# A change to a kernel

A Trainium2 kernel in raw Bass. Each change is traced through the code before it is run; then its result is given, and at the end why.

## The inputs

From the reference program:

~~~python
D_MODEL = 1024
BATCH = 1
SEQ = 1024
DEPTH = 1
DEC_BATCH = 8
DEC_SEQ = 4
PAST_LEN = 4096
PAGE_SIZE = 128
N_HEADS = 8
QK_NOPE = 64
QK_ROPE = 32
V_DIM = 64
Q_LORA = 384
KV_LORA = 256
CONV_DIM = 512
CONV_WIDTH = 31
D_FF = 2816
N_MEM = 256
MEM_HEADS = 4
MEM_HEAD_DIM = D_MODEL // MEM_HEADS
ROPE_BASE = 10000.0
EPS = 1e-6
QUERY_BLOCK = 128
NEG_INF = -1e30
ATTN_SCALE = (QK_NOPE + QK_ROPE) ** -0.5
MEM_SCALE = MEM_HEAD_DIM ** -0.5
D_IN = Q_LORA + KV_LORA + QK_ROPE + 2 * CONV_DIM
D_MIX = N_HEADS * V_DIM + CONV_DIM
kernel_name = 'hymba_mla_conformer_macaron_decoder_step'
~~~

The reference program's inputs, by name, type and shape:

~~~text
x_prompt: float32 [1, 1024, 1024]
x_sample: float32 [8, 4, 1024]
mem_prompt: float32 [1, 256, 1024]
cache_kv_latent: float32 [1, 320, 128, 256]
cache_k_rope: float32 [1, 320, 128, 32]
state_conv: float32 [1, 8, 30, 512]
cache_mem_k: float32 [1, 8, 256, 4, 256]
cache_mem_v: float32 [1, 8, 256, 4, 256]
page_table: int32 [8, 32]
ffn1_norm: float32 [1, 1024]
ffn1_w_gate: float32 [1, 1024, 2816]
ffn1_w_up: float32 [1, 1024, 2816]
ffn1_w_down: float32 [1, 2816, 1024]
mix_norm: float32 [1, 1024]
w_in: float32 [1, 1024, 1696]
q_norm: float32 [1, 384]
w_q_up: float32 [1, 384, 768]
kv_norm: float32 [1, 256]
w_k_up: float32 [1, 256, 8, 64]
w_v_up: float32 [1, 256, 8, 64]
conv_w: float32 [1, 31, 512]
conv_b: float32 [1, 512]
conv_ln_g: float32 [1, 512]
conv_ln_b: float32 [1, 512]
w_out: float32 [1, 1024, 1024]
cross_norm: float32 [1, 1024]
mem_norm: float32 [1, 1024]
w_cq: float32 [1, 1024, 1024]
w_mk: float32 [1, 1024, 1024]
w_mv: float32 [1, 1024, 1024]
w_co: float32 [1, 1024, 1024]
ffn2_norm: float32 [1, 1024]
ffn2_w_gate: float32 [1, 1024, 2816]
ffn2_w_up: float32 [1, 1024, 2816]
ffn2_w_down: float32 [1, 2816, 1024]
final_norm: float32 [1024]
~~~

## The kernel

This version passes the check below. Parts that the changes do not touch are left out, as marked.

~~~python
from contextlib import ExitStack
import numpy as np
import concourse.bass as bass
from concourse import mybir
F32 = mybir.dt.float32
F32R = mybir.dt.float32r
I32 = mybir.dt.int32
ALU = mybir.AluOpType
ACT = mybir.ActivationFunctionType
AX_X = mybir.AxisListType.X
P = 128
D_MODEL = 1024
SEQ = 1024
DEC_BATCH = 8
DEC_SEQ = 4
PAST_LEN = 4096
PAGE = 128
N_HEADS = 8
QK_NOPE = 64
QK_ROPE = 32
QK = QK_NOPE + QK_ROPE
V_DIM = 64
Q_LORA = 384
KV_LORA = 256
CONV_DIM = 512
CONV_WIDTH = 31
# ... lines 27 to 35 left out
NS = DEC_BATCH * DEC_SEQ
T = SEQ + NS
NTT = 3
TT = T // NTT
KC = D_MODEL // P
QT = SEQ // P
PAST = CONV_WIDTH - 1
# ... lines 43 to 52 left out
US = PAST + SEQ + DEC_BATCH * (PAST + DEC_SEQ)
U_S0 = PAST + SEQ
# ... lines 55 to 66 left out
G_LNG = 57
G_LNB = 61
N_G = 65
C_IDENT = 0
C_ONES = 128
C_CMASK = 256
C_ROT = 384
C_SEL = C_ROT + P
# ... lines 75 to 79 left out
C_SIN = C_COS + T
# ... lines 81 to 87 left out
    half = QK_ROPE // 2
# ... lines 89 to 108 left out
class Steps:
    def __init__(self, eng, sem):
        self.eng, self.sem, self.base, self.n, self.stack = eng, sem, 0, 0, []
    def mark(self, ins):
        ins.then_inc(self.sem, 1)
        self.n += 1
# ... lines 115 to 123 left out
def hybrid_layer(nc, a, o):
    ctx = ExitStack()
    with ctx:
        base0 = -(-nc.sbuf_base // 32) * 32
        limit = nc.sbuf_usable_end
        def at(name, shape, off, dt=F32):
            size = 4
            for s in shape[1:]:
                size *= s
            assert off + size <= limit, (name, off, size, limit)
            return nc.alloc_sbuf_tensor_at(name, shape, dt, offset=off)
        cur = [base0]
        def put(name, shape, dt=F32):
            off = cur[0]
# ... lines 138 to 142 left out
        x_off = cur[0]
# ... lines 144 to 152 left out
        gains = put("gains", [P, N_G])
        conv_w = put("conv_w", [P, 4, CONV_WIDTH])
        epsc = put("epsc", [P, 1])
# ... lines 156 to 159 left out
        c_s = put("c_s", [P, 2, NS])
        c_snat = put("c_snat", [P, KV_LORA])
        kr_s = put("kr_s", [P, NS])
        rest = cur[0]
        ident = const[:, C_IDENT:C_IDENT + P]
        ones = const[:, C_ONES:C_ONES + P]
        h_hi = at("h_hi", [P, KC, T], rest, F32R)
        h_lo = at("h_lo", [P, KC, T], rest + 4 * KC * T, F32R)
        h_end = rest + 8 * KC * T
        GMAX = max(FF_GROUPS)
        g_hi = at("g_hi", [P, GMAX, T], h_end, F32R)
        g_lo = at("g_lo", [P, GMAX, T], h_end + 4 * GMAX * T, F32R)
        tmp_ffn = h_end + 8 * GMAX * T
        x_in = at("x_in", [P, 2, D_MODEL], h_end)
# ... lines 174 to 183 stand in the diff
        nt_ffn = late_tiles("_ffn", tmp_ffn, tmp_ffn + 24 * TT, tmp_ffn + 36 * TT, tmp_ffn + 48 * TT)
        silu_t = at("silu_t", [P, NTT, TT], tmp_ffn)
        gated = at("gated", [P, NTT, TT], tmp_ffn + 12 * TT)
        z = at("z", [P, 6, T], h_end)
        z_end = h_end + 4 * 6 * T
        o_off = (limit - 4 * 9 * 512) // 32 * 32
# ... lines 190 to 202 stand in the diff
        st_in = at("st_in", [120, 2, CONV_DIM], x_off + 4 * 9 * (KV_LORA + QK_ROPE) + 4096)
# ... lines 204 to 220 stand in the diff
        SLOT = 4 * ROW_KEYS * KV_LORA
        kr_off = rest + SLOT
        c_off = [rest] + [kr_off + 8 * ROW_KEYS * QK_ROPE + n * SLOT for n in range(SLOTS - 1)]
        c_nat = [at("c_nat%d" % n, [P, ROW_KEYS, KV_LORA], off) for n, off in enumerate(c_off)]
        kr_nat = at("kr_nat", [P, 2, ROW_KEYS * QK_ROPE], kr_off)
# ... lines 226 to 274 left out
        ps = ctx.enter_context(nc.psum_tensor("ps", [P, 8, 512], F32))
# ... lines 276 to 284 left out
        x_landed = [sem("x_wq_and_ring0"), sem("x_wq_and_ring1")]
# ... lines 286 to 289 left out
        def product(pe, out, slot, c0, m, hi, lo, start, stop, first_of_unit=False):
# ... lines 291 to 295 left out
        gains_in_d, pages_in, aux_landed, rows_done = (
            sem(n) for n in ("gains_landed_and_ring", "pages_in_and_ring", "aux_landed", "rows_done"))
# ... lines 298 to 307 left out
            sem(n) for n in ("u_sig", "u_mul", "st_dve", "krot_mm_and_st_pe", "kr_done", "kvt_pe_krs_mm_and_cst_pe", "kvt_act",
                             "cst_act", "ns_done", "k_mm", "k_act", "v_mm", "v_dve"))
        st_pe, krs_mm, cs_mmx = (krot_mm, NTT), (kvt_pe, QT + 1), (kvt_pe, QT + 2)
# ... lines 311 to 313 left out
        x_moved, ropes_in, wq_split = sem("x_kept_and_back"), sem("ropes_in_and_ring"), sem("wq_split")
# ... lines 315 to 338 left out
        steps = Steps(nc.vector, chain)
# ... lines 340 to 362 left out
        sin = const[0:QK_ROPE, C_SIN:C_SIN + T]
        rot4 = const[:, C_ROT:C_ROT + P]
        rot = const[QK_NOPE:QK, C_ROT + QK_NOPE:C_ROT + QK]
        sel = const[QK_NOPE:QK, C_SEL:C_SEL + QK_ROPE]
        sel4 = const[QK_NOPE:QK, C_SEL:C_SEL + P]
        fold = const[:, C_FOLD:C_FOLD + P]
        ident_r = const[QK_NOPE:QK, C_IDENT + QK_NOPE:C_IDENT + QK]
        un_done = sem("un_done")
        uy_f = uy[:, :, :].rearrange("p a b -> p (a b)")
# ... lines 372 to 397 left out
        xo_hi, xo_lo = ([x[:, 0:4, SEQ:T].rearrange("p (h c) n -> p c h n", c=2) for x in pair]
                        for pair in ((h_hi, hx_hi), (h_lo, hx_lo)))
        norm_ends = [0, 0, 0]
# ... lines 401 to 491 stand in the diff
                                                         Norm.s_hi, Norm.s_lo)
            def __init__(self, g0, nt, hi, lo, early=True, split=True):
                self.g0, self.nt, self.rs, self.hi, self.lo, self.early = g0, nt, nt["rs"], hi, lo, early
                self.of, self.ot = norm_ends[:2]
                norm_ends[0] += KC * NTT
                norm_ends[1] += NTT
                if split:
                    self.splits_follow()
# ... lines 500 to 502 left out
            def split_done(self, tt, k=KC - 1):
                return self.s_lo, self.oh + (NTT * k + tt + 1 if self.early else KC * tt + k + 1)
# ... lines 505 to 545 left out
            def sum(self, pe, tt):
                pe.wait_ge(self.s_acc, self.of + NTT * (KC - 1) + tt + 1 if self.of else KC * (tt + 1))
                if tt >= 2:
                    pe.wait_ge(self.s_rt, self.ot + tt - 1)
                pe.matmul(ps[:, 6 + tt % 2, 0:TT], ones, self.nt["acc"][:, tt, :], start=True, stop=True).then_inc(self.s_ms, KC)
# ... lines 551 to 553 left out
            def root(self, act, tt):
                act.wait_ge(self.s_ms, self.of + KC * (tt + 1))
                if tt >= 2:
                    act.wait_ge(self.s_rs, self.ot + tt - 1)
                act.activation(self.nt["rt"][:, tt % 2, :], ps[:, 6 + tt % 2, 0:TT], ACT.Sqrt, bias=epsc[:, 0:1],
                               scale=1.0 / D_MODEL).then_inc(self.s_rt, 1)
# ... lines 560 to 565 left out
            def low(self, dve, tt, k):
                dve.wait_ge(self.s_hi, self.oh + (NTT * k + tt + 1 if self.early else KC * tt + k + 1))
                dve.scalar_tensor_tensor(
                    out=self.lo(k, tt * TT, TT), in0=x_res[:, k, tt * TT:(tt + 1) * TT],
                    scalar=gains[:, self.g0 + k:self.g0 + k + 1], in1=self.hi(k, tt * TT, TT).bitcast(F32),
                    op0=ALU.mult, op1=ALU.subtract).then_inc(self.s_lo, 1)
# ... lines 572 to 596 left out
            def __init__(self, nth, u0, norm, nxt, wg, wu, wd):
                self.u0, self.wg, self.wu, self.wd = u0, wg, wu, wd
                self.oc, self.od, self.nth = nth * self.CHUNKS, nth * self.DOWNS, nth
                self.norm, self.nxt = norm, nxt
# ... lines 601 to 667 left out
            def act(self, act):
                self.norm.roots(act)
                for r in range(FF_ROUNDS):
                    for gi, (c0, n) in enumerate(FF_SIZES):
                        with act.Fori(0, n) as c:
                            chunk = r * FF_SPAN + c0 + c
                            for tt in range(NTT):
                                act.wait_ge(self.gate_scaled, self.oc + NTT * chunk + tt + NTT + 1)
                                act.activation(silu_t[:, tt, :], silu_t[:, tt, :], ACT.Silu).then_inc(self.silu_done, 1)
                            for tt in range(NTT):
                                act.wait_ge(self.mul_done, self.oc + NTT * chunk + tt + NTT + 1)
                                act.activation(g_hi[:, bass.ds(c, 1), tt * TT:(tt + 1) * TT], gated[:, tt:tt + 1, :],
                                               ACT.Copy).then_inc(self.ghi_done, 1)
                for k in range(KC):
                    value = 2 * NTT + self.od + self.DOWNS - NTT * KC + NTT * k
                    if self.nth == 0:
                        self.nxt.taken_up(act, k, self.x_ready, value)
                        continue
                    for tt in range(NTT):
                        act.wait_ge(self.x_ready, value + tt + 1)
                        self.nxt.square(act, k, tt)
                    for tt in range(NTT):
                        x = x_res[:, k, tt * TT:(tt + 1) * TT]
                        act.wait_ge(self.nxt.s_sq, self.nxt.of + NTT * k + tt + 1)
                        act.activation(x, x, ACT.Copy, scale=gains[:, G_FINAL + k:G_FINAL + k + 1]).then_inc(y_gained[0], 1)
# ... lines 693 to 761 left out
        class OutProjection:
            mm_done, taken = sem("linear_mm"), sem("linear_taken")
            BLOCKS = 2 * KC
            def __init__(self, nth, name, u0, nxt, hi, lo):
                self.nxt, self.u0, self.o, self.hi, self.lo = nxt, u0, nth * NTT * self.BLOCKS, hi, lo
                self.w = a[name][0].rearrange("(k p) f -> p k f", p=P)
# ... lines 768 to 809 left out
            def act(self, act):
                for mb in range(KC):
                    self.nxt.taken_up(act, mb, self.taken, self.o + 2 * NTT + NTT * KC + NTT * mb)
# ... lines 813 to 822 left out
        ffn1_n = LateNorm(G_FFN1, nt_ffn, h_high, h_low, early=False)
        mix_n = LateNorm(G_MIX, nt_ffn, h_high, h_low)
# ... lines 825 to 835 stand in the diff
        fin_n = LateNorm(G_FINAL, nt_ffn, None, None, split=False)
        w_co = OutProjection(1, "w_co", U_CO, ffn2_n, hc_high, hc_low)
        ffn2 = FFN(1, U_FFN2, ffn2_n, fin_n, a["ffn2_w_gate"][0], a["ffn2_w_up"][0], a["ffn2_w_down"][0])
        TOK = [(t * P, P) for t in range(QT)] + [(SEQ, NS)]
# ... lines 840 to 842 left out
        def _(sp):
            sp.dma_start(const[:, :], a["const"]).then_inc(const_in, 16)
            for i, (c0, w) in enumerate(TOK):
                if i >= 2:
                    sp.wait_ge(xt_done, 2 * (i - 1))
                src = a["x_prompt"][0, c0:c0 + w, :] if i < QT else a["x_sample"].rearrange("b t d -> (b t) d")
# ... lines 849 to 866 left out
            for m, cols in enumerate([0, P, 2 * P, 3 * P, 4 * P, KR0]):
                sp.wait_ge(w_split, U_WIN + m - 1)
                sp.dma_start(dst[m % 2], wr[:, :, cols:cols + P]).then_inc(w_landed[m % 2], 16)
                if m == 1:
                    sp.wait_ge(*ffn1.done())
                    sp.dma_start(x_keep, x_res[:, :, :].rearrange("p k t -> p (k t)")).then_inc(x_moved, 16)
            with sp.Fori(0, 4) as j:
# ... lines 874 to 896 stand in the diff
            sp.wait_ge(cs_stored, 16 * CS_DMAS)
            sp.wait_ge(ropes_in, 16 * N_HEADS)
            for r in range(2):
                sp.wait_ge(rope_done, NTT * (r + 1))
                for n in range(4):
                    sp.dma_start(q_all[QK_NOPE:QK, 4 * r + n, :], qr_raw[n * QK_ROPE:(n + 1) * QK_ROPE, r, :]).then_inc(ropes_in, 16)
            sp.wait_ge(v_mm, QT)
            sp.dma_start(wk_raw, a["w_k_up"][0].rearrange("(k p) h d -> p k (h d)", p=P)).then_inc(aux_landed, 16)
            sp.wait_ge(ql_mm, 3)
            sp.dma_start(mem_in[:, :, :], a["mem_prompt"][0].rearrange("(t p) d -> p t d", p=P)).then_inc(aux_landed, 16)
# ... lines 907 to 937 left out
            def ring_load(g):
                b, c = g // 4, g % 4
                src = a["cache_mem_k" if c < 2 else "cache_mem_v"][0, b].rearrange("(t p) h d -> t p (h d)", p=P)[c % 2]
# ... lines 941 to 968 left out
        def _(pool):
# ... lines 970 to 977 left out
            def low_part(m, s, w=1024):
                pool.wait_ge(w_hi_done, 2 * m + s + 1)
                pool.tensor_tensor(w_lo[:, s, 0:w], w_raw[:, s, 0:w], w_hi[:, s, 0:w].bitcast(F32),
                                   ALU.subtract).then_inc(w_split, 1)
            pool.wait_ge(const_in, 16)
            split(0, 0, True)
            split(0, 1, True)
# ... lines 985 to 993 stand in the diff
                pool.wait_ge(wq_landed[k % 2], WQ_LANDED[k % 2] + 16 * (k // 2 + 1))
                raw = raw.rearrange("p (h c) -> p h c", c=QK)
                parts = [(raw[:, :, c0:c1], *(x[:, k, N_HEADS * c0:N_HEADS * c1].rearrange("p (h c) -> p h c", h=N_HEADS)
                                             for x in (wq_hi, wq_lo))) for c0, c1 in ((0, QK_NOPE), (QK_NOPE, QK))]
                for src, hi, _ in parts:
                    pool.tensor_copy(hi, src).then_inc(wq_split, 1)
                for n, (src, hi, lo) in enumerate(parts):
                    pool.wait_ge(wq_split, 4 * k + n + 1)
                    pool.tensor_tensor(lo, src, hi.bitcast(F32), ALU.subtract).then_inc(wq_split, 1)
# ... lines 1003 to 1028 left out
        def _(pe):
# ... lines 1030 to 1048 left out
            def in_unit(m, s):
                pe.wait_ge(w_split, U_WIN + 2 * m + s + 1)
                for tt in range(NTT):
                    pe.wait_ge(z_dve, NTT * (2 * m + s) + tt + 1)
                    for k in range(KC):
                        mm = mix_n.product(pe, ps[:, NTT * s + tt, 0:TT], s, k, tt)
                    mm.then_inc(z_mm, 1)
            for s in range(2):
                in_unit(0, s)
                mix_n.sums_after(pe, s)
            with pe.Fori(1, 3) as m:
# ... lines 1060 to 1066 stand in the diff
                        if s == 0:
                            pe.wait_ge(z_dve, 8 * NTT - 4 + 4 * j + (1, 2, 4)[tt])
                        else:
                            pe.wait_ge(gate_rs, NTT * j + tt + 1)
                        for k in range(KC):
# ... lines 1072 to 1111 stand in the diff
                for k in range(2):
                    mm = product(pe, ps[:, i % 4, :], 0, k * 512 + (i // 2) * P, P,
# ... lines 1114 to 1121 stand in the diff
                for k in range(2):
                    hi, lo = (x[:, k, t * P:(t + 1) * P] for x in (ckv_hi, ckv_lo))
                    w = [x[:, 1, k * 512:(k + 1) * 512] for x in (w_hi, w_lo)]
                    mm = pe.matmul(ps[:, 4 + t % 2, :], hi, w[0], start=(k == 0), stop=False)
# ... lines 1126 to 1130 left out
            pe.wait_ge(*q_n.split_all())
            pe.wait_ge(k_act, 2 * N_HEADS)
            pe.wait_ge(v_dve, QT)
            pe.wait_ge(cs_act, 2)
            pe.wait_ge(wq_split, 12)
            def q_group(i):
                rope, n, tt = QG[i]
# ... lines 1138 to 1144 stand in the diff
                    pe.matmul(out, w[0], hi, start=(k == 0), stop=False)
                    pe.matmul(out, w[0], lo, start=False, stop=False)
                    mm = pe.matmul(out, w[1], hi, start=False, stop=(k == 2))
# ... lines 1148 to 1181 left out
            def values(i):
                t, hs = SETS[i]
                half, first, _ = half_of(i)
# ... lines 1185 to 1545 left out
        def _(act):
            for i, (c0, w) in enumerate(TOK):
                act.wait_ge(xt_done, 2 * i + 1)
                act.activation(x_res[:, 0:4, c0:c0 + w],
                               ps[:, 2 * (i % 2), :].rearrange("p (k n) -> p k n", k=4)[:, :, 0:w],
                               ACT.Copy).then_inc(xt_act, 1)
# ... lines 1552 to 1558 left out
                for k in range(KC):
                    ffn1_n.high(act, tt, k)
# ... lines 1561 to 1588 stand in the diff
                          a["state_conv"][0, :, DEC_SEQ:PAST, :].rearrange("b w c -> b (w c)")).then_inc(cs_stored, 16)
# ... lines 1590 to 1603 stand in the diff
                if rope:
                    act.activation(qr_raw[:, n, cols], ps[:, i % 6, 0:TT], ACT.Copy, scale=ATTN_SCALE).then_inc(q_ev, 1)
                    continue
                if n == 0 and tt == 0:
                    act.wait_ge(kv_stored, 16 * 4)
                    act.wait_ge(cs_stored, 16 * CS_DMAS)
                    act.wait_ge(st_dve, 8)
                    act.wait_ge(ropes_in, 16 * N_HEADS)
# ... lines 1612 to 1614 left out
            def exps(i):
# ... lines 1616 to 1619 left out
                for g in range(len(SETS[i][1])):
                    act.activation(p_t[:, i % 3, g * n:(g + 1) * n], set_scores(i)[:, g, :], ACT.Exp,
                                   bias=neg_max(i)[:, g:g + 1], scale=1.0).then_inc(exp_done, 1)
# ... lines 1623 to 1644 left out
            def d_exp(b, d):
# ... lines 1646 to 1649 left out
                if d < 2:
                    rows, out, src = P, p_soft[:, d * 512:(d + 1) * 512], ps[:, 4 + d, :]
                else:
                    rows, out, src = NS, p_soft[0:NS, 1024:1024 + NS], s_new[:, b, :]
# ... lines 1654 to 1820 left out
        def _(dve):
# ... lines 1822 to 1843 left out
            rs = mix_n.rs
            steps.mark(dve.memset(uy[:, 1:5, 0:PAST], 0.0))
            def z_scaled(m, s, tt):
                dve.wait_ge(z_mm, 2 * NTT * m + NTT * s + tt + 1)
                dve.tensor_tensor(z[:, bass.ds(2 * m + s, 1), tt * TT:(tt + 1) * TT], ps[:, NTT * s + tt:NTT * s + tt + 1, 0:TT],
                                  rs[:, tt:tt + 1, :], ALU.mult).then_inc(z_dve, 1)
# ... lines 1850 to 1854 left out
                    z_scaled(0, s, tt)
            with dve.Fori(1, 3) as m:
# ... lines 1857 to 1875 stand in the diff
                    dve.tensor_tensor(sig_t[:, tt, :], ps[:, NTT + tt, 0:TT], rs[:, tt, :], ALU.mult).then_inc(gate_rs, 1)
# ... lines 1877 to 1912 stand in the diff
            dve.tensor_scalar(rows[:, :], pages[:, :], float(ROWS), const[:, C_ROW:C_ROW + 1], ALU.mult,
                              ALU.add).then_inc(rows_done, 1)
# ... lines 1915 to 2226 left out
def kernel(**inputs):
# ... lines 2228 to 2236 left out
    a["const"] = nc.dram_tensor("in_const", (P, N_C), F32, kind="ExternalInput").ap()
# ... lines 2238 to 2241 left out
~~~

## The check

Each version is built for the chip and then run in the instruction-level simulator with its race detector on. The run must end, and the outputs must be finite and agree with the reference within bounds. A version can fail by a data race, a semaphore race, a deadlock, NaN or inf, wrong values, a read of memory that it has not written, or a refusal by the build. The simulator fills memory that was never written with NaN and refuses most reads of bytes that still belong to an earlier tile.

## Change 1, to the kernel above

~~~diff
--- before.py
+++ after.py
@@ -174,10 +174,6 @@
         vrows = at("vrows", [N_G, P], h_end + 8192)
         cwrows = at("cwrows", [CONV_WIDTH, CONV_DIM], h_end + 8192 + 512)
         y_out = at("y_out", [P, QT + 1, D_MODEL], rest)
-        def norm_tiles(tag, off):
-            sz = 4 * TT
-            return dict(sq=at("sq" + tag, [P, 4, TT], off), xn=at("xn" + tag, [P, 4, TT], off + 4 * sz),
-                        rt=at("rt" + tag, [P, 2, TT], off + 8 * sz), rs=at("rs" + tag, [P, 2, TT], off + 10 * sz))
         def late_tiles(tag, squares, factors, sums, roots):
             return dict(sq=at("sq" + tag, [P, NTT, TT], squares), rs=at("rs" + tag, [P, NTT, TT], factors),
                         acc=at("acc" + tag, [P, NTT, TT], sums), rt=at("rt" + tag, [P, 2, TT], roots))
@@ -190,13 +186,16 @@
         uy_off = o_off - 4 * 5 * US
         uy_off = uy_off // 32 * 32
         o_nat = at("o_nat", [P, QT + 1, N_HEADS * V_DIM], o_off)
-        nt_mix = norm_tiles("_mix", o_off)
+        nt_mix = dict(sq=at("sq_mix", [P, 3, TT], uy_off), rt=at("rt_mix", [P, 2, TT], o_off + 32 * TT), rs=at("rs_mix", [P, 2, TT], o_off + 40 * TT))
         uy = at("uy", [P, 5, US], uy_off)
         assert z_end <= uy_off, (z_end, uy_off)
+        XS = x_off + 4 * 9 * (KV_LORA + QK_ROPE) + 8704 + 4 * T
         cq_hi = at("cq_hi", [P, 3, T], rest, F32R)
-        cq_lo = at("cq_lo", [P, 3, T], rest + 12 * T, F32R)
-        ckv_hi = at("ckv_hi", [P, 2, T], rest + 24 * T, F32R)
-        ckv_lo = at("ckv_lo", [P, 2, T], rest + 32 * T, F32R)
+        cq_lo0 = at("cq_lo0", [P, T], rest + 12 * T, F32R)
+        cq_lo12 = at("cq_lo12", [P, 2, T], h_end + 4 * T, F32R)
+        ckv_hi = at("ckv_hi", [P, 2, T], XS, F32R)
+        ckv_lo = at("ckv_lo", [P, 2, T], h_end + 12 * T, F32R)
+        assert XS + 8 * T <= x_off + 4 * KC * T
         kv_stage = at("kv_stage", [P, QT + 1, KV_LORA], x_off)
         kr_stage = at("kr_stage", [P, QT + 1, QK_ROPE], x_off + 4 * 9 * KV_LORA)
         u_stage = at("u_stage", [NS, 2, CONV_DIM], x_off + 4 * 9 * (KV_LORA + QK_ROPE))
@@ -204,17 +203,19 @@
         u_new = at("u_new", [P, 4, NS], x_off + 4 * 9 * (KV_LORA + QK_ROPE) + 8192)
         kr_f = at("kr_f", [P, T], x_off + 4 * 9 * (KV_LORA + QK_ROPE) + 8704)
         q_all = at("q_all", [QK, N_HEADS, T], x_off)
-        v_all = at("v_all", [P, QT, N_HEADS, V_DIM + 1], rest + 40 * T)
-        v_end = rest + 40 * T + 4 * QT * N_HEADS * (V_DIM + 1)
+        v_all = at("v_all", [P, QT, N_HEADS, V_DIM + 1], rest + 20480)
+        v_end = rest + 20480 + 4 * QT * N_HEADS * (V_DIM + 1)
         k_all = at("k_all", [QK, N_HEADS, SEQ], v_end)
         assert v_end + 4 * N_HEADS * SEQ <= uy_off, (v_end, uy_off)
         wq_hi = at("wq_hi", [P, 3, N_HEADS * QK], o_off, F32R)
         wq_lo = at("wq_lo", [P, 3, N_HEADS * QK], o_off + 12 * N_HEADS * QK, F32R)
-        qr_raw = at("qr_raw", [P, 2, T], rest + 24 * T)
-        qr_rot = at("qr_rot", [P, 2, TT], rest + 32 * T)
-        p_t = at("p_t", [P, 3, SEQ], rest + 20480)
-        pt_t = at("pt_t", [P, 2, SEQ], rest + 32768)
-        assert 32768 + 8 * SEQ <= 40 * T
+        k_end = v_end + 4 * N_HEADS * SEQ
+        assert 16 * T <= 20480 and k_end <= h_end + 4 * T
+        qr_raw = at("qr_raw", [P, 2, T], h_end + 12 * T)
+        qr_rot = at("qr_rot", [P, 2, TT], h_end + 20 * T)
+        p_t = at("p_t", [P, 3, SEQ], -(-k_end // 32) * 32)
+        pt_t = at("pt_t", [P, 2, SEQ], -(-k_end // 32) * 32 + 12 * SEQ)
+        assert -(-k_end // 32) * 32 + 20 * SEQ <= uy_off and h_end + 20 * T + 8 * TT <= uy_off
         sig_t = at("sig_t", [P, NTT, TT], o_off)
         rope_t = at("rope_t", [P, TT], o_off + 12 * 4 * TT)
         assert 13 * 4 * TT <= 4 * 9 * 512
@@ -401,91 +402,68 @@
         class Norm:
             s_sq, s_ms, s_rt, s_rs, s_xn, s_hi, s_lo = (
                 sem("norm_" + s) for s in ("squares", "sums", "roots", "recips", "scaled", "hi", "lo"))
-            def __init__(self, n, width, g0, tiles, nt, src, hi=None, lo=None, inplace=None, ready=(), pool_low=False):
-                self.pool_low = pool_low
+            def __init__(self, n, width, g0, tiles, nt, src, hi, lo, by_plane, second):
+                self.second = second
                 self.n, self.width, self.g0, self.tiles, self.nt = n, width, g0, tiles, nt
-                self.src, self.hi, self.lo, self.inplace, self.ready = src, hi, lo, inplace, ready
+                self.src, self.hi, self.lo = src, hi, lo
                 self.of, self.ot, self.oh = norm_ends
                 norm_ends[0] += n * len(tiles)
                 norm_ends[1] += len(tiles)
-                norm_ends[2] += n * len(tiles) if hi else 0
-            def split_done(self, tt):
-                return self.s_lo, self.oh + (tt + 1) * self.n
+                norm_ends[2] += n * len(tiles)
+                self.split_order = ([(tt, k) for k in range(n) for tt in range(NTT)] if by_plane else
+                                    [(tt, k) for tt in range(NTT) for k in range(n)])
             def scaled_all(self):
                 return self.s_xn, self.of + self.n * len(self.tiles)
+            def split_planes(self, k):
+                return self.s_lo, self.oh + max(i for i, (_, kk) in enumerate(self.split_order) if kk <= k) + 1
             def split_all(self):
-                return self.split_done(len(self.tiles) - 1)
-            def xn(self, k, tt):
-                c0, w = self.tiles[tt]
-                if self.inplace:
-                    return self.inplace(k, c0, w)
-                return self.nt["xn"][:, (tt * self.n + k) % 4, 0:w]
+                return self.s_lo, self.oh + len(self.split_order)
             def squares(self, act, tt):
                 c0, w = self.tiles[tt]
                 for k in range(self.n):
+                    i = self.of + tt * self.n + k
+                    sq = tt * self.n + k
+                    if sq >= 3 or self.second:
+                        act.wait_ge(self.s_ms, max(i - 2, self.of))
+                    act.activation(self.nt["sq"][:, sq % 3, 0:w], self.src(k, c0, w), ACT.Square).then_inc(self.s_sq, 1)
+            def root(self, act, tt):
+                act.wait_ge(self.s_ms, self.of + (tt + 1) * self.n)
+                if tt >= 2 or self.second:
+                    act.wait_ge(self.s_rs, self.ot + max(tt - 1, 0))
+                w = self.tiles[tt][1]
+                act.activation(self.nt["rt"][:, tt % 2, 0:w], ps[:, 6 + tt % 2, 0:w], ACT.Sqrt,
+                               bias=epsc[:, 0:1], scale=1.0 / self.width).then_inc(self.s_rt, 1)
+            def highs(self, act):
+                for tt, k in self.split_order:
+                    c0, w = self.tiles[tt]
+                    act.wait_ge(self.s_xn, self.of + tt * self.n + k + 1)
+                    act.activation(self.hi(k, c0, w), self.src(k, c0, w), ACT.Copy).then_inc(self.s_hi, 1)
+            def sum(self, pe, tt):
+                w = self.tiles[tt][1]
+                if tt >= 2:
+                    pe.wait_ge(self.s_rt, self.ot + tt - 1)
+                for k in range(self.n):
                     i = tt * self.n + k
-                    if i >= 4:
-                        act.wait_ge(self.s_ms, self.of + i - 3)
-                    act.activation(self.nt["sq"][:, i % 4, 0:w], self.src(k, c0, w), ACT.Square).then_inc(self.s_sq, 1)
-            def act(self, act):
-                for s, v in self.ready:
-                    act.wait_ge(s, v)
-                self.squares(act, 0)
+                    pe.wait_ge(self.s_sq, self.of + i + 1)
+                    pe.matmul(ps[:, 6 + tt % 2, 0:w], ones, self.nt["sq"][:, i % 3, 0:w],
+                              start=(k == 0), stop=(k == self.n - 1)).then_inc(self.s_ms, 1)
+            def lows(self, pool):
+                for i, (tt, k) in enumerate(self.split_order):
+                    c0, w = self.tiles[tt]
+                    pool.wait_ge(self.s_hi, self.oh + i + 1)
+                    pool.tensor_tensor(self.lo(k, c0, w), self.src(k, c0, w), self.hi(k, c0, w).bitcast(F32),
+                                       ALU.subtract).then_inc(self.s_lo, 1)
+            def scale(self, dve):
                 for tt, (c0, w) in enumerate(self.tiles):
-                    act.wait_ge(self.s_ms, self.of + (tt + 1) * self.n)
-                    if tt >= 2:
-                        act.wait_ge(self.s_rs, self.ot + tt - 1)
-                    act.activation(self.nt["rt"][:, tt % 2, 0:w], ps[:, 6 + tt % 2, 0:w], ACT.Sqrt,
-                                   bias=epsc[:, 0:1], scale=1.0 / self.width).then_inc(self.s_rt, 1)
-                    if tt + 1 < len(self.tiles):
-                        self.squares(act, tt + 1)
-                    if self.hi:
-                        for k in range(self.n):
-                            act.wait_ge(self.s_xn, self.of + tt * self.n + k + 1)
-                            act.activation(self.hi(k, c0, w), self.xn(k, tt), ACT.Copy).then_inc(self.s_hi, 1)
-            def pe(self, pe):
-                for tt, (c0, w) in enumerate(self.tiles):
-                    if tt >= 2:
-                        pe.wait_ge(self.s_rt, self.ot + tt - 1)
-                    for k in range(self.n):
-                        i = tt * self.n + k
-                        pe.wait_ge(self.s_sq, self.of + i + 1)
-                        pe.matmul(ps[:, 6 + tt % 2, 0:w], ones, self.nt["sq"][:, i % 4, 0:w],
-                                  start=(k == 0), stop=(k == self.n - 1)).then_inc(self.s_ms, 1)
-            def low(self, eng, i):
-                tt, k = i // self.n, i % self.n
-                c0, w = self.tiles[tt]
-                eng.wait_ge(self.s_hi, self.oh + i + 1)
-                eng.tensor_tensor(self.lo(k, c0, w), self.xn(k, tt), self.hi(k, c0, w).bitcast(F32),
-                                  ALU.subtract).then_inc(self.s_lo, 1)
-            def pool(self, pool):
-                for i in range(len(self.tiles) * self.n):
-                    self.low(pool, i)
-            def dve(self, dve):
-                for s, v in self.ready:
-                    dve.wait_ge(s, v)
-                def low(i):
-                    self.low(dve, i)
-                for tt, (c0, w) in enumerate(self.tiles):
-                    if tt >= 2:
-                        dve.wait_ge(self.s_xn, self.of + (tt - 1) * self.n)
+                    if tt >= 2 or self.second:
+                        dve.wait_ge(self.s_xn, self.of + max(tt - 1, 0) * self.n)
                     dve.wait_ge(self.s_rt, self.ot + tt + 1)
                     dve.reciprocal(self.nt["rs"][:, tt % 2, 0:w], self.nt["rt"][:, tt % 2, 0:w]).then_inc(self.s_rs, 1)
                     dve.wait_ge(self.s_rs, self.ot + tt + 1)
                     for k in range(self.n):
-                        i = tt * self.n + k
-                        if self.hi and not self.pool_low and i >= 4:
-                            dve.wait_ge(self.s_lo, self.oh + i - 3)
-                        dve.scalar_tensor_tensor(
-                            out=self.xn(k, tt), in0=self.src(k, c0, w), scalar=gains[:, self.g0 + k:self.g0 + k + 1],
-                            in1=self.nt["rs"][:, tt % 2, 0:w], op0=ALU.mult, op1=ALU.mult).then_inc(self.s_xn, 1)
-                        if self.hi and not self.pool_low and i >= 2:
-                            low(i - 2)
-                if self.hi and not self.pool_low:
-                    total = len(self.tiles) * self.n
-                    low(total - 2)
-                    low(total - 1)
-                    dve.wait_ge(*self.split_all())
+                        y = self.src(k, c0, w)
+                        dve.scalar_tensor_tensor(out=y, in0=y, scalar=gains[:, self.g0 + k:self.g0 + k + 1],
+                                                 in1=self.nt["rs"][:, tt % 2, 0:w], op0=ALU.mult, op1=ALU.mult).then_inc(self.s_xn, 1)
         TILES = [(t * TT, TT) for t in range(NTT)]
         class LateNorm:
             s_sq, s_ms, s_rt, s_rs, s_acc, s_hi, s_lo = (Norm.s_sq, Norm.s_ms, Norm.s_rt, Norm.s_rs, Norm.s_xn,
@@ -825,11 +803,11 @@
         ffn1 = FFN(0, 0, ffn1_n, mix_n, a["ffn1_w_gate"][0], a["ffn1_w_up"][0], a["ffn1_w_down"][0])
         z_dve, z_mm, gate_rs = sem("z_dve"), sem("z_mm"), sem("conv_gate_scaled")
         kv_n = Norm(2, KV_LORA, G_KV, TILES, nt_mix, lambda k, c0, w: z[:, 3 + k, c0:c0 + w],
-                    lambda k, c0, w: ckv_hi[:, k, c0:c0 + w], lambda k, c0, w: ckv_lo[:, k, c0:c0 + w],
-                    inplace=lambda k, c0, w: z[:, 3 + k, c0:c0 + w], pool_low=True)
+                    lambda k, c0, w: ckv_hi[:, k, c0:c0 + w], lambda k, c0, w: ckv_lo[:, k, c0:c0 + w], False, False)
+        def cq_low(k, c0, w):
+            return cq_lo12[:, k - 1, c0:c0 + w] if k else cq_lo0[:, c0:c0 + w]
         q_n = Norm(3, Q_LORA, G_Q, TILES, nt_mix, lambda k, c0, w: z[:, k, c0:c0 + w],
-                   lambda k, c0, w: cq_hi[:, k, c0:c0 + w], lambda k, c0, w: cq_lo[:, k, c0:c0 + w],
-                   inplace=lambda k, c0, w: z[:, k, c0:c0 + w], pool_low=True)
+                   lambda k, c0, w: cq_hi[:, k, c0:c0 + w], cq_low, True, True)
         cross_n = LateNorm(G_CROSS, nt_cross, hc_high, hc_low)
         w_out = OutProjection(0, "w_out", U_OUT, cross_n, h_high, h_low)
         ffn2_n = LateNorm(G_FFN2, nt_ffn, h_high, h_low)
@@ -874,23 +852,21 @@
                 for s in range(2):
                     sp.wait_ge(w_split, U_WIN + 6 + 2 * j + s - 1)
                     sp.dma_start(dst[s], wr[:, :, bass.ds(j * P + A0 + s * CONV_DIM, P)]).then_inc(w_landed[s], 16)
+            sp.wait_ge(x_moved, 16)
+            sp.dma_start(st_in[:, :, :], a["state_conv"][0].rearrange("(a b) w c -> (b w) a c", a=2)).then_inc(aux_landed, 16)
             for s, name in enumerate(("w_k_up", "w_v_up")):
                 sp.wait_ge(w_split, U_KV + s - 1)
                 sp.dma_start(w_raw[:, s, :].rearrange("p (k f) -> p k f", k=2),
                              a[name][0].rearrange("(k p) h d -> p k (h d)", p=P)).then_inc(w_landed[s], 16)
-            sp.wait_ge(z_mm, 14 * NTT)
-            sp.wait_ge(x_moved, 16)
-            sp.dma_start(st_in[:, :, :], a["state_conv"][0].rearrange("(a b) w c -> (b w) a c", a=2)).then_inc(aux_landed, 16)
             for k in range(3):
                 if k < 2:
                     sp.wait_ge(w_split, U_KV + k + 1)
                 else:
                     sp.wait_ge(wq_split, 4)
                 sp.dma_start(w_raw[:, k % 2, 0:N_HEADS * QK], a["w_q_up"][0, k * P:(k + 1) * P, :]).then_inc(wq_landed[k % 2], 16)
+            sp.wait_ge(z_mm, 14 * NTT)
             sp.wait_ge(kr_done, NTT)
-            sp.wait_ge(ns_done, 3)
-            sp.wait_ge(kvt_act, 2 * (QT + 1))
-            sp.wait_ge(*q_n.split_all())
+            sp.wait_ge(*q_n.split_planes(0))
             for h in range(N_HEADS):
                 sp.dma_start(k_all[QK_NOPE:QK, h, :], kr_f[QK_NOPE:QK, 0:SEQ]).then_inc(ropes_in, 16)
             sp.wait_ge(kv_stored, 16 * 4)
@@ -985,9 +961,11 @@
             with pool.Fori(1, U_KV // 2) as m:
                 split(m, 0)
                 split(m, 1)
+            pool.wait_ge(kvt_pe, QT + 1)
+            pool.wait_ge(ns_done, 1)
+            kv_n.lows(pool)
             split(U_KV // 2, 0)
-            kv_n.pool(pool)
-            q_n.pool(pool)
+            q_n.lows(pool)
             split(U_KV // 2, 1)
             for k in range(3):
                 raw = w_raw[:, k % 2, 0:N_HEADS * QK]
@@ -1060,7 +1038,56 @@
                 for s in range(2):
                     in_unit(m, s)
             pe.wait_ge(z_dve, 8 * NTT)
-            with pe.Fori(0, 4) as j:
+            def keys_turned_rope(tt):
+                c0, w = TILES[tt]
+                if tt >= 2:
+                    pe.wait_ge(kr_done, tt - 1)
+                pe.matmul(ps[0:QK_ROPE, 6 + tt % 2, 0:w], rot, z[QK_NOPE:QK, 5, c0:c0 + w], start=True, stop=True).then_inc(krot_mm, 1)
+            def kv_turned(i):
+                c0, w = TOK[i]
+                if i == 0:
+                    pe.wait_ge(q_n.s_rt, q_n.ot + NTT)
+                    pe.wait_ge(*kv_n.scaled_all())
+                if i >= 2:
+                    pe.wait_ge(kvt_act, 2 * (i - 1))
+                for k in range(2):
+                    pe.transpose(ps[0:w, 6 + i % 2, k * P:(k + 1) * P], z[:, 3 + k, c0:c0 + w], ident)
+                pe.transpose(ps[0:w, 6 + i % 2, 256:256 + QK_ROPE], kr_f[QK_NOPE:QK, c0:c0 + w], ident_r).then_inc(kvt_pe, 1)
+            def state_turned(half):
+                pe.wait_ge(kvt_act, 2 * (QT + 1))
+                pe.wait_ge(aux_landed, 16)
+                if half:
+                    pe.wait_ge(ns_done, 3)
+                for k in range(4):
+                    mm = pe.transpose(ps[:, 6 + half, k * 120:(k + 1) * 120], st_in[:, half, k * P:(k + 1) * P],
+                                      ident[0:120, 0:120])
+                mm.then_inc(st_pe[0], 1)
+            def between(n):
+                if n == 0:
+                    keys_turned_rope(0)
+                    keys_turned_rope(1)
+                elif n == 2:
+                    keys_turned_rope(2)
+                elif n == 4:
+                    pe.wait_ge(kr_done, NTT)
+                    kv_n.sum(pe, 0)
+                    kv_n.sum(pe, 1)
+                elif n == 5:
+                    kv_n.sum(pe, 2)
+                elif n == 7:
+                    pe.wait_ge(kv_n.s_rt, kv_n.ot + NTT)
+                    q_n.sum(pe, 0)
+                    q_n.sum(pe, 1)
+                elif n == 8:
+                    q_n.sum(pe, 2)
+                elif 12 <= n <= 12 + QT:
+                    kv_turned(n - 12)
+                elif n == 21:
+                    pe.wait_ge(kvt_act, 2 * QT)
+                    pe.matmul(ps[0:QK_ROPE, 7, 0:NS], sel, kr_f[QK_NOPE:QK, SEQ:T], start=True, stop=True).then_inc(krs_mm[0], 1)
+                elif n >= 22:
+                    state_turned(n - 22)
+            for j in range(4):
                 for s in range(2):
                     pe.wait_ge(w_split, U_WIN + 6 + 2 * j + s + 1)
                     for tt in range(NTT):
@@ -1072,40 +1099,11 @@
                             mm = product(pe, ps[:, NTT * s + tt, 0:TT], s, k * P, P, h_hi[:, k, tt * TT:(tt + 1) * TT],
                                          h_lo[:, k, tt * TT:(tt + 1) * TT], k == 0, k == KC - 1, tt == 0 and k == 0)
                         mm.then_inc(z_mm, 1)
-            pe.wait_ge(u_mul, 20)
-            pe.wait_ge(u_sig, 15)
-            for tt, (c0, w) in enumerate(TILES):
-                pe.matmul(ps[0:QK_ROPE, 2 + tt, 0:w], rot, z[QK_NOPE:QK, 5, c0:c0 + w], start=True,
-                          stop=True).then_inc(krot_mm, 1)
-            kv_n.pe(pe)
-            q_n.pe(pe)
-            pe.wait_ge(aux_landed, 16)
-            for half in range(2):
-                for k in range(4):
-                    mm = pe.transpose(ps[:, half, k * 120:(k + 1) * 120], st_in[:, half, k * P:(k + 1) * P],
-                                      ident[0:120, 0:120])
-                mm.then_inc(st_pe[0], 1)
-            pe.wait_ge(st_dve, 8)
-            pe.wait_ge(kr_done, NTT)
-            pe.wait_ge(*kv_n.scaled_all())
-            for i, (c0, w) in enumerate(TOK):
-                if i >= 2:
-                    pe.wait_ge(kvt_act, 2 * (i - 1))
-                for k in range(2):
-                    pe.transpose(ps[0:w, i % 2, k * P:(k + 1) * P], z[:, 3 + k, c0:c0 + w], ident)
-                pe.transpose(ps[0:w, i % 2, 256:256 + QK_ROPE], kr_f[QK_NOPE:QK, c0:c0 + w], ident_r).then_inc(kvt_pe, 1)
-            pe.matmul(ps[0:QK_ROPE, 5, 0:NS], sel, kr_f[QK_NOPE:QK, SEQ:T], start=True, stop=True).then_inc(krs_mm[0], 1)
-            pe.wait_ge(q_n.s_rt, q_n.ot + NTT)
-            for k in range(4):
-                mm = pe.transpose(ps[0:PAST, 6, k * P:(k + 1) * P], uy[:, 1 + k, SEQ:SEQ + PAST], ident)
-            mm.then_inc(cs_mmx[0], 1)
-            pe.wait_ge(un_done, 4)
-            for k in range(4):
-                mm = pe.transpose(ps[0:NS, 7, k * P:(k + 1) * P], u_new[:, k, :], ident)
-            mm.then_inc(cs_mmx[0], 1)
+                        between(6 * j + 3 * s + tt)
+            pe.wait_ge(z_dve, 8 * NTT + 16)
+            pe.wait_ge(gate_rs, 5 * NTT)
             pe.wait_ge(*kv_n.split_all())
             pe.wait_ge(w_split, U_KV + 1)
-            pe.wait_ge(kvt_act, 2 * (QT + 1))
             for i in range(N_HEADS):
                 if i >= 4:
                     pe.wait_ge(k_act, 2 * (i - 3))
@@ -1114,8 +1112,16 @@
                                  ckv_hi[:, k, (i % 2) * 512:(i % 2 + 1) * 512],
                                  ckv_lo[:, k, (i % 2) * 512:(i % 2 + 1) * 512], k == 0, k == 1, i == 0 and k == 0)
                 mm.then_inc(k_mm, 1)
+            pe.wait_ge(u_mul, 20)
+            pe.wait_ge(st_dve, 8)
+            for k in range(4):
+                mm = pe.transpose(ps[0:PAST, 6, k * P:(k + 1) * P], uy[:, 1 + k, SEQ:SEQ + PAST], ident)
+            mm.then_inc(cs_mmx[0], 1)
+            pe.wait_ge(un_done, 4)
+            for k in range(4):
+                mm = pe.transpose(ps[0:NS, 7, k * P:(k + 1) * P], u_new[:, k, :], ident)
+            mm.then_inc(cs_mmx[0], 1)
             pe.wait_ge(w_split, U_KV + 2)
-            pe.wait_ge(ns_done, 3)
             for t in range(QT):
                 if t >= 2:
                     pe.wait_ge(v_dve, t - 1)
@@ -1138,7 +1144,7 @@
                 if i >= 6:
                     pe.wait_ge(q_ev, Q_EV[i - 5])
                 for k in range(3):
-                    hi, lo = (x[:, k, tt * TT:(tt + 1) * TT] for x in (cq_hi, cq_lo))
+                    hi, lo = cq_hi[:, k, tt * TT:(tt + 1) * TT], cq_low(k, tt * TT, TT)
                     c0 = N_HEADS * QK_NOPE + n * P if rope else n * P
                     w = [x[:, k, c0:c0 + P] for x in (wq_hi, wq_lo)]
                     out = ps[:, i % 6, 0:TT]
@@ -1561,28 +1567,56 @@
             ffn1.act(act)
             mix_n.roots(act)
             act.nop().then_inc(u_sig, NTT)
-            with act.Fori(0, 4) as j:
+            def sigmoids(j):
                 for tt in range(NTT):
                     act.wait_ge(gate_rs, NTT * j + tt + NTT + 1)
                     act.activation(sig_t[:, tt, :], sig_t[:, tt, :], ACT.Sigmoid).then_inc(u_sig, 1)
-            act.wait_ge(u_mul, 20)
+            def kv_taken(i):
+                c0, w = TOK[i]
+                act.wait_ge(kvt_pe, i + 1)
+                act.activation(kv_stage[0:w, i, :], ps[0:w, 6 + i % 2, 0:KV_LORA], ACT.Copy).then_inc(kvt_act, 1)
+                act.activation(kr_stage[0:w, i, :], ps[0:w, 6 + i % 2, 256:256 + QK_ROPE], ACT.Copy).then_inc(kvt_act, 1)
             act.wait_ge(z_dve, 8 * NTT)
-            kv_n.act(act)
-            q_n.act(act)
+            kv_n.squares(act, 0)
+            kv_n.squares(act, 1)
+            kv_n.root(act, 0)
+            kv_n.squares(act, 2)
+            kv_n.root(act, 1)
+            sigmoids(0)
+            kv_n.root(act, 2)
+            q_n.squares(act, 0)
+            q_n.squares(act, 1)
+            q_n.root(act, 0)
+            q_n.squares(act, 2)
+            q_n.root(act, 1)
+            sigmoids(1)
+            q_n.root(act, 2)
             act.wait_ge(x_moved, 16)
-            for i, (c0, w) in enumerate(TOK):
-                act.wait_ge(kvt_pe, i + 1)
-                act.activation(kv_stage[0:w, i, :], ps[0:w, i % 2, 0:KV_LORA], ACT.Copy).then_inc(kvt_act, 1)
-                act.activation(kr_stage[0:w, i, :], ps[0:w, i % 2, 256:256 + QK_ROPE], ACT.Copy).then_inc(kvt_act, 1)
-            act.wait_ge(cs_mmx[0], cs_mmx[1] + 1)
-            act.activation(u_stage[0:PAST, 0, :], ps[0:PAST, 6, :], ACT.Copy).then_inc(cs_act, 1)
-            act.wait_ge(cs_mmx[0], cs_mmx[1] + 2)
-            act.activation(u_stage[0:NS, 1, :], ps[0:NS, 7, :], ACT.Copy).then_inc(cs_act, 1)
+            kv_n.highs(act)
+            for i in range(5):
+                kv_taken(i)
+            sigmoids(2)
+            for i in range(5, QT + 1):
+                kv_taken(i)
+            sigmoids(3)
             act.wait_ge(kvt_act, 2 * (QT + 1))
             act.dma_start(o[2][0, 0].rearrange("(t p) c -> p t c", p=P), kv_stage[:, 0:QT, :]).then_inc(kv_stored, 16)
             act.dma_start(o[3][0, 0].rearrange("(t p) c -> p t c", p=P), kr_stage[:, 0:QT, :]).then_inc(kv_stored, 16)
             act.dma_start(o[7][0].rearrange("b t c -> (b t) c"), kv_stage[0:NS, QT, :]).then_inc(kv_stored, 16)
             act.dma_start(o[8][0].rearrange("b t c -> (b t) c"), kr_stage[0:NS, QT, :]).then_inc(kv_stored, 16)
+            act.wait_ge(z_mm, 14 * NTT)
+            q_n.highs(act)
+            for i in range(N_HEADS):
+                if i == N_HEADS - 2:
+                    act.wait_ge(*q_n.split_planes(0))
+                act.wait_ge(k_mm, i + 1)
+                for n in range(2):
+                    act.activation(k_all[0:QK_NOPE, i // 2 * 2 + n, (i % 2) * 512:(i % 2 + 1) * 512],
+                                   ps[n * QK_NOPE:(n + 1) * QK_NOPE, i % 4, :], ACT.Copy).then_inc(k_act, 1)
+            act.wait_ge(cs_mmx[0], cs_mmx[1] + 1)
+            act.activation(u_stage[0:PAST, 0, :], ps[0:PAST, 6, :], ACT.Copy).then_inc(cs_act, 1)
+            act.wait_ge(cs_mmx[0], cs_mmx[1] + 2)
+            act.activation(u_stage[0:NS, 1, :], ps[0:NS, 7, :], ACT.Copy).then_inc(cs_act, 1)
             act.wait_ge(cs_act, 2)
             act.dma_start(o[4][0, 0], u_stage[0:PAST, 0, :]).then_inc(cs_stored, 16)
             act.dma_start(o[9][0, :, 0:PAST - DEC_SEQ, :].rearrange("b w c -> b (w c)"),
@@ -1590,14 +1624,6 @@
             for b in range(DEC_BATCH):
                 act.dma_start(o[9][0, b, PAST - DEC_SEQ:PAST, :],
                               u_stage[b * DEC_SEQ:(b + 1) * DEC_SEQ, 1, :]).then_inc(cs_stored, 16)
-            act.wait_ge(ns_done, 3)
-            act.wait_ge(*q_n.split_all())
-            act.wait_ge(kr_done, NTT)
-            for i in range(N_HEADS):
-                act.wait_ge(k_mm, i + 1)
-                for n in range(2):
-                    act.activation(k_all[0:QK_NOPE, i // 2 * 2 + n, (i % 2) * 512:(i % 2 + 1) * 512],
-                                   ps[n * QK_NOPE:(n + 1) * QK_NOPE, i % 4, :], ACT.Copy).then_inc(k_act, 1)
             for i, (rope, n, tt) in enumerate(QG):
                 cols = slice(tt * TT, (tt + 1) * TT)
                 act.wait_ge(qp_mm, i + 1)
@@ -1857,19 +1883,20 @@
                 for s in range(2):
                     for tt in range(NTT):
                         z_scaled(m, s, tt)
-            with dve.Fori(0, 4) as j:
-                def conv_input(tt):
-                    n = min(TT, SEQ - tt * TT)
-                    parts = [(uy[:, bass.ds(j + 1, 1), PAST + tt * TT:PAST + tt * TT + n], lambda x: x[:, tt:tt + 1, 0:n])]
-                    if n < TT:
-                        parts.append((uy_f[:, bass.ds((j + 1) * US + U_S0, US - U_S0)].rearrange(
-                            "p (b w) -> p b w", b=DEC_BATCH)[:, :, PAST:PAST + DEC_SEQ],
-                            lambda x: x[:, tt, n:TT].rearrange("p (b w) -> p b w", b=DEC_BATCH)))
-                    return parts
+            def conv_input(j, tt):
+                n = min(TT, SEQ - tt * TT)
+                parts = [(uy[:, bass.ds(j + 1, 1), PAST + tt * TT:PAST + tt * TT + n], lambda x: x[:, tt:tt + 1, 0:n])]
+                if n < TT:
+                    parts.append((uy_f[:, bass.ds((j + 1) * US + U_S0, US - U_S0)].rearrange(
+                        "p (b w) -> p b w", b=DEC_BATCH)[:, :, PAST:PAST + DEC_SEQ],
+                        lambda x: x[:, tt, n:TT].rearrange("p (b w) -> p b w", b=DEC_BATCH)))
+                return parts
+            def conv_values(j):
                 for tt in range(NTT):
                     dve.wait_ge(z_mm, 6 * NTT + 2 * NTT * j + tt + 1)
-                    for u, cut in conv_input(tt):
+                    for u, cut in conv_input(j, tt):
                         dve.tensor_tensor(u, cut(ps), cut(rs), ALU.mult).then_inc(z_dve, 1)
+            def conv_gates(j):
                 for tt in range(NTT):
                     dve.wait_ge(z_mm, 6 * NTT + 2 * NTT * j + NTT + tt + 1)
                     dve.wait_ge(u_mul, 4 * j + (1, 2, 4)[tt])
@@ -1877,36 +1904,47 @@
                 dve.wait_ge(z_dve, 8 * NTT + 4 * (j + 1))
                 for tt in range(NTT):
                     dve.wait_ge(u_sig, NTT * j + tt + NTT + 1)
-                    for u, cut in conv_input(tt):
+                    for u, cut in conv_input(j, tt):
                         dve.tensor_tensor(u, u, cut(sig_t), ALU.mult).then_inc(u_mul, 1)
+            conv_values(0)
             dve.wait_ge(x_moved, 16)
             for tt, (c0, w) in enumerate(TILES):
                 dve.wait_ge(krot_mm, tt + 1)
                 if tt:
                     dve.wait_ge(kr_done, tt)
-                steps.mark(dve.tensor_tensor(rope_t[QK_NOPE:QK, 0:w], ps[0:QK_ROPE, 2 + tt, 0:w], sin[:, c0:c0 + w], ALU.mult))
+                steps.mark(dve.tensor_tensor(rope_t[QK_NOPE:QK, 0:w], ps[0:QK_ROPE, 6 + tt % 2, 0:w], sin[:, c0:c0 + w], ALU.mult))
                 x = z[QK_NOPE:QK, 5, c0:c0 + w]
                 steps.mark(dve.tensor_tensor(x, x, cos[:, c0:c0 + w], ALU.mult))
                 steps.wait()
                 dve.tensor_tensor(kr_f[QK_NOPE:QK, c0:c0 + w], x, rope_t[QK_NOPE:QK, 0:w], ALU.add).then_inc(kr_done, 1)
-            kv_n.dve(dve)
-            q_n.dve(dve)
+            conv_gates(0)
+            kv_n.scale(dve)
+            conv_values(1)
+            conv_gates(1)
+            q_n.scale(dve)
+            conv_values(2)
+            conv_gates(2)
+            conv_values(3)
+            dve.wait_ge(*kv_n.scaled_all())
+            dve.tensor_copy(c_s[:, :, :], z[:, 3:5, SEQ:T]).then_inc(ns_done, 1)
+            dve.wait_ge(kvt_act, 2 * (QT + 1))
+            dve.tensor_copy(c_snat[0:NS, :], kv_stage[0:NS, QT, :]).then_inc(ns_done, 1)
+            dve.wait_ge(krs_mm[0], krs_mm[1] + 1)
+            dve.tensor_copy(kr_s[0:QK_ROPE, :], ps[0:QK_ROPE, 7, 0:NS]).then_inc(ns_done, 1)
+            conv_gates(3)
             for half in range(2):
                 dve.wait_ge(st_pe[0], st_pe[1] + half + 1)
                 for k in range(4):
                     old = uy[:, 1 + k, U_S0:US].rearrange("p (b w) -> p b w", b=DEC_BATCH)[:, 4 * half:4 * half + 4, 0:PAST]
-                    dve.tensor_copy(old, ps[:, half, k * 120:(k + 1) * 120].rearrange("p (b w) -> p b w", b=4))\
+                    dve.tensor_copy(old, ps[:, 6 + half, k * 120:(k + 1) * 120].rearrange("p (b w) -> p b w", b=4))\
                        .then_inc(st_dve, 1)
             dve.wait_ge(u_mul, 20)
             for k in range(4):
                 new = uy[:, 1 + k, U_S0:US].rearrange("p (b w) -> p b w", b=DEC_BATCH)[:, :, PAST:]
                 dve.tensor_copy(u_new[:, k, :].rearrange("p (b w) -> p b w", b=DEC_BATCH), new).then_inc(un_done, 1)
-            dve.wait_ge(*kv_n.scaled_all())
-            dve.tensor_copy(c_s[:, :, :], z[:, 3:5, SEQ:T]).then_inc(ns_done, 1)
-            dve.wait_ge(kvt_act, 2 * (QT + 1))
-            dve.tensor_copy(c_snat[0:NS, :], kv_stage[0:NS, QT, :]).then_inc(ns_done, 1)
-            dve.wait_ge(krs_mm[0], krs_mm[1] + 1)
-            dve.tensor_copy(kr_s[0:QK_ROPE, :], ps[0:QK_ROPE, 5, 0:NS]).then_inc(ns_done, 1)
+            dve.wait_ge(st_dve, 8)
+            dve.wait_ge(un_done, 4)
+            dve.wait_ge(z_mm, 14 * NTT)
             steps.mark(dve.memset(v_all[:, :, :, V_DIM:V_DIM + 1], 1.0))
             dve.wait_ge(pages_in, 16 * HALF_PAGES)
             dve.wait_ge(const_in, 16)
~~~

### Trace

1. Hunks in order.
- Layout 1: `norm_tiles` goes. `sq_mix` has 3 slots at `uy_off`; `rt_mix` and `rs_mix` sit at `o_off+32*TT` and `o_off+40*TT`. `ckv_hi` moves to `XS`, `ckv_lo` to `h_end+12T`, `cq_lo` is cut in two.
- Layout 2: `v_all`, `k_all`, `qr_raw`, `qr_rot`, `p_t`, `pt_t` move; `wq_hi` stays at `o_off`, as does `sig_t`.
- `Norm`: split into `squares`, `root`, `highs`, `sum`, `lows`, `scale`.
- Norm objects: `cq_low` is added.
- SP: the `st_in` load is earlier; the `z_mm` wait moves behind the wq loads.
- Pool: `kv_n.lows` follows two waits, then `q_n.lows`, then the wq split.
- PE: `between(n)` fills banks 6 and 7 during the conv units; cs transposes follow `k_mm`.
- Act: `sigmoids(j)` is interleaved and `act.wait_ge(u_mul, 20)` disappears.
- DVE: `conv_values` and `conv_gates` are interleaved with rope and the norms.

2. Layout, with T=1056 and TT=352. In x, `kr_f` ends at 10368+8704+4224=23296, which is XS; `ckv_hi` ends at 31744, below 33792. h_end is rest+67584. `v_all` is rest+20480 to 37120 and `k_all` ends at rest+69888, or h_end+2304, inside z plane 0 (4224 bytes). `cq_lo12` lies exactly on z planes 1 and 2, `ckv_lo` on planes 3 and 4, so those lows are elementwise in place. `sq_mix` takes 4224 of uy plane 0's 5304 bytes, and `conv_values` and `conv_gates` write planes 1 to 4.

3. Does `ckv_lo` overwrite z before its readers finish? The last readers are the PE transposes (pool waits `kvt_pe, QT + 1`), the `c_s` copy (`ns_done, 1`) and the Act high copies (`s_hi`). All three are waited for.

4. Does `k_all` trample z plane 0? Head 7 starts at rest+65792 and alone crosses h_end. Act waits for `split_planes(0)` at i=6, whose heads are 6 and 7. For plane order the last index with kk<=0 is 2, so the value is oh+3, plane 0's three lows. SP waits for the same value. The h tiles are covered by `z_mm, 14 * NTT`, that is 18+24=42. `v_all` gets that wait on DVE.

5. Square slots: kv index 3 waits for sum of+1, which freed slot 0. q index 0 waits for `self.of`, all six kv sums; q index 3 waits for of+1. Root slots: q root 0 waits for all kv reciprocals, and q reciprocal 0 for all kv scalings. These reuse counts hold.

6. PSUM banks 6 and 7. Rope tile 2 waits for `kr_done` 1; kv sums at n=4 wait for `kr_done` 3; q sums at n=7 for all kv roots; `kv_turned(0)` at n=12 for all q roots; `kv_turned(8)` for `kvt_act` 14. At n=21 the matmul into bank 7 waits for `kvt_act` 16, TOK 7's evacuation. State half 0 waits for 18, half 1 for `ns_done` 3, and the cs transposes for `st_dve` 8. Banks 0 to 5 are guarded by the z_dve and gate_rs waits, with 40 and 15 before `k_mm`. No collision is found.

7. Is there a cycle? First trip: conv_values(0) needs n=0..2, rope needs n=0,1,2, and n=4 needs kr_done 3, which DVE gives before conv_gates(0). Act does kv roots 0 and 1, then sigmoids(0); kv sum 2 at n=5 needs squares(2) and root 0, both earlier on Act. Root 2 needs reciprocal 1, after conv_gates(0). Middle: n=12 needs q root 2, after q reciprocal 1, after conv_gates(1), which needs PE only to n=11. Act's five kv_taken need n=16, whose gate waits reach 8, from gates(1). Last: n=20 precedes sigmoids(3); DVE needs n=21 for `krs_mm`, where PE waits for gate_rs 10, from gates(2). n=23 waits for ns_done 3, which DVE gives before conv_gates(3). Pool's `kvt_pe` wait comes after splitting every conv weight. No cycle appears.

8. Now the removed `act.wait_ge(u_mul, 20)`. It kept the q norm, and thus Pool's wq split, behind all conv multiplies. `sig_t` is [o_off, o_off+4224). `wq_hi` starts at o_off, and k=0's first copy writes 512 fp32, bytes 0..2047, across sig_t tile 0 (0..1407) and part of tile 1. The last readers of sig_t are DVE's `dve.tensor_tensor(u, u, cut(sig_t), ALU.mult).then_inc(u_mul, 1)` in conv_gates(3), which raise u_mul to 20. What orders them before `pool.tensor_copy(hi, src)`?

9. Follow Pool back. `wq_landed` comes from an SP DMA that waits for `w_split, U_KV + k + 1`, Pool's own counter. `q_n.lows` waits for `s_hi`, from `q_n.highs`. Act reaches that after sigmoids(3), `kvt_act`, `z_mm` 42 and `s_xn`. Sigmoids(3) waits for gate_rs 15, which precedes the multiplies on DVE; it produces their input and does not wait for them. `s_xn` was finished by `q_n.scale` before conv_values(2). `z_mm` 42 comes from PE, whose last unit waits for gate_rs 10 to 12. ns_done 1 also precedes conv_gates(3).

10. Who else waits for u_mul 20? PE does after the `k_mm` loop, and DVE before `u_new`. Could Pool depend on that PE point? The printed waits do not say so: Pool's remaining step is `split(U_KV // 2, 1)`, refilling slot 1, last read by the j=3, s=1 unit, finished at z_mm 42. The body of `split` (lines 970 to 977) is left out; PE itself waits for `w_split, U_KV + 2` after its u_mul wait, so making Pool wait for later PE work would risk a circle. The engines are independent per the Trainium skill's architecture page, so DVE's reads and Pool's write are unordered.

11. Are the other tiles under wq safe? `rs` of the ffn norm is last read by the gate_rs multiply, which Act awaited. `rt_mix` and `rs_mix` end at s_xn, and `rope_t` at kr_done. Only the final sig_t multiplies are exposed. In time they would normally finish earlier, as nine Act copies and Pool subtractions intervene, so values would probably be right; an ordering-based detector still sees no edge.

12. Remaining places: `qr_raw` overlays `ckv_lo` and is written after PE's `v_dve, QT` gate. `q_all` overlays `ckv_hi` under the same gate. The attention waits behind `p_t` are left out. `st_in` at x_off+14464 follows `x_moved`.

13. Weighing: banks, slot counts and progress hold. The one fault found is the lost edge from the last `u_mul` to Pool's first write of `wq_hi` over `sig_t`. The forecast is a reported data race in SBUF, with doubt only from the unseen `split` body.

Verdict before the run: it fails with a data race (chance of passing: 23 in 100).

### Result

The version failed with a data race.

~~~text
RaceCondition: Single-core race (core 0)
WRITE(wq_hi_97) without proper synchronization with prior op READ(sig_t_103) which is DVE instruction #570, but this WRITE is only synchronized with DVE instructions through #569.
Prior Instruction I-14516 : DVE TensorTensor wait:S[u_sig]>=13 out=[dt.float32@uy_82_set+5334:[[6630, 128], [1, 352]]] in=[dt.float32@uy_82_set+5334:[[6630, 128], [1, 352]], dt.float32@sig_t_103_set:[[1056, 128], [1, 352]]] op=AluOpType.mult  update:S[u_mul]++1
Current Instruction I-1001 :  PL TensorCopy wait:S[x_wq_and_ring0]>=96 out=[dt.float32r@wq_hi_97_set:[[2304, 128], [1, 512]]] in=[dt.float32@w_raw_50_set:[[2048, 128], [96, 8], [1, 64]]]  update:S[wq_split]++1
~~~

## Trying a fix

Step 8 found this fault. WRITE(wq_hi_97), I-1001, is Pool's k=0 copy waiting only on x_wq_and_ring0 at 96. READ(sig_t_103), DVE #570, waits for u_sig 13, hence tile 0 of conv_gates(3). Pool must itself wait for u_mul 20, which also covers the tile 1 read.

~~~diff
--- before.py
+++ after.py
@@ -968,4 +968,5 @@
             q_n.lows(pool)
             split(U_KV // 2, 1)
+            pool.wait_ge(u_mul, 20)
             for k in range(3):
                 raw = w_raw[:, k % 2, 0:N_HEADS * QK]
~~~

The count 20 is the last conv multiply, so every read of sig_t precedes both wq tiles. The wait stands after the split that raises w_split to U_KV + 2. The last multiplies need gate products, sigmoids, kvt_act, krs_mm and ns_done, none of which needs wq_split, so no circle appears. Interleaving stays intact. The remaining risk is a second fault in the moved layout or left-out attention lines, which the first report may have hidden. Chance of passing: 83 in 100.

The patched version passed the check.

The run confirms that waiting for `u_mul` 20 clears the report and closes no circle in the simulator; the patched version was not run on a chip. The patch cures the fault, giving up the overlap of Pool's wq split with the last conv multiplies; SP's third wq load waits for `wq_split` 4, so it and the SP loads behind it also fall after those multiplies. The try's list of needs is inexact: no wait before the last multiplies asks for `ns_done`, which DVE raises earlier in its own order and PE awaits only after its last conv unit, while PE's wait for `aux_landed` 16 before that unit's last tile is left out of the list. Neither needs `wq_split`, so its conclusion stands. "Pool must itself wait" is too strong: an Act wait for the same count before `q_n.highs(act)` would also order the copy, through `s_hi`. The printed lines show no further place to mend.

## Why change 1 failed

The rule comes from the message: a write must be ordered after the prior read. The Trainium skill's architecture page says that engines synchronize only through semaphores.

Before the change, Act's wait stood before both norms, so the `s_hi` counts that Pool needs came after every multiply.

On a chip an early write would corrupt the gates; whether it would come early enough is unclear (not run).

The trace in hindsight. The forecast of the trace was right. Steps 8 and 9 decided it and hold.

Step 7 has a slip: "Root 2 needs reciprocal 1". In its zero-based naming the awaited value `ot+1` is reached by tile 0's reciprocal; the same holds for "after q reciprocal 1". Its absence of a cycle stands.

Step 10 left `split` unseen and warned that making Pool wait for later PE work would risk a circle; the message settles that no edge existed, and the patched version waits for DVE's count without a deadlock. Step 11 on the ffn norm's `rs` rests on left-out group sizes. The patched version's pass supports the bank, slot and progress steps in the simulator only. The run showed no second fault.

To carry over. When a rescheduling removes a wait between two phases, list every buffer overlay it protected and look for a replacement edge from the old tile's last reader; a wait for that reader's input is not enough.
